# Re-timing of the bias-table copies, x-row loads and row sums across the memory key/value phase, with ordered weight differences in the seven-product class

A Trainium2 kernel in Tile, reviewed for correctness before it was run.

## The reference

~~~python
import math
import jax, jax.numpy as jnp
from jax import lax
import numpy as np
D_MODEL = 2048
BATCH = 1
SEQ = 256
DEPTH = 4
N_MIXERS = 3
EPS = 1e-6
BLOCK = 128
NEG_INF = -1e30
N_BUCKETS = 32
MAX_DISTANCE = 128
N_BIAS_HEADS = 32
MEM_LEN = 256
MEM_HEADS = 4
MEM_HEAD_DIM = 256
MEM_WIDTH = MEM_HEADS * MEM_HEAD_DIM
SELF_WIDTH = D_MODEL
BRANCH_WIDTH = SELF_WIDTH + MEM_WIDTH
A_HEADS = 16
A_Q_LORA = 1536
A_KV_LORA = 512
A_NOPE = 128
A_ROPE = 64
A_V = 128
ROPE_THETA = 10000.0
A_IN = A_Q_LORA + A_KV_LORA + A_ROPE + MEM_WIDTH + BRANCH_WIDTH
B_HEADS = N_BIAS_HEADS
B_KV_HEADS = 4
B_HEAD_DIM = 64
IDX_HEADS = 16
IDX_DIM = 64
IDX_TOPK_MAX = 256
B_IN = (B_HEADS * B_HEAD_DIM + 2 * B_KV_HEADS * B_HEAD_DIM + IDX_HEADS * IDX_DIM
        + IDX_DIM + IDX_HEADS + MEM_WIDTH + BRANCH_WIDTH)
C_HEADS = N_BIAS_HEADS
C_KV_HEADS = 4
C_HEAD_DIM = 64
WINDOW = 128
C_IN = C_HEADS * C_HEAD_DIM + 2 * C_KV_HEADS * C_HEAD_DIM + MEM_WIDTH + BRANCH_WIDTH
N_A = (DEPTH + 2) // 3
N_B = (DEPTH + 1) // 3
N_C = DEPTH // 3
kernel_name = "hybrid_mla_dsa_swa_interleaved"
def _rmsnorm(x, g):
    xf = x.astype(jnp.float32)
    y = xf * lax.rsqrt(jnp.mean(xf * xf, axis=-1, keepdims=True) + EPS)
    return (y * g.astype(jnp.float32)).astype(x.dtype)
def _split(h, sizes):
    offs = [int(v) for v in np.cumsum(sizes)[:-1]]
    return jnp.split(h, offs, axis=-1)
def _rope(x):
    S, d = x.shape[1], x.shape[-1]
    inv = 1.0 / (ROPE_THETA ** (jnp.arange(0, d, 2, dtype=jnp.float32) / d))
    ang = jnp.arange(S, dtype=jnp.float32)[:, None] * inv[None, :]
    if x.ndim == 4:
        ang = ang[:, None, :]
    cos, sin = jnp.cos(ang), jnp.sin(ang)
    xf = x.astype(jnp.float32)
    x1, x2 = xf[..., : d // 2], xf[..., d // 2:]
    return jnp.concatenate([x1 * cos - x2 * sin, x2 * cos + x1 * sin], axis=-1).astype(x.dtype)
def _t5_bucket(rel):
    n = jnp.maximum(rel, 0)
    max_exact = N_BUCKETS // 2
    nf = jnp.maximum(n, 1).astype(jnp.float32)
    large = max_exact + (jnp.log(nf / max_exact) / math.log(MAX_DISTANCE / max_exact)
                         * (N_BUCKETS - max_exact)).astype(jnp.int32)
    large = jnp.minimum(large, N_BUCKETS - 1)
    return jnp.where(n < max_exact, n, large)
def _to_blocks(t):
    B, S = t.shape[0], t.shape[1]
    return t.reshape((B, S // BLOCK, BLOCK) + t.shape[2:]).swapaxes(0, 1)
def _from_blocks(o):
    nb, B = o.shape[0], o.shape[1]
    return o.swapaxes(0, 1).reshape((B, nb * BLOCK) + o.shape[3:])
def _mla_branch(h, w_in, q_norm, w_uq, kv_norm, w_ukv):
    B, S, _ = h.shape
    nb = S // BLOCK
    c_q, c_kv, k_rope, mq, gate = _split(h @ w_in, [A_Q_LORA, A_KV_LORA, A_ROPE, MEM_WIDTH, BRANCH_WIDTH])
    q = (_rmsnorm(c_q, q_norm) @ w_uq).reshape(B, S, A_HEADS, A_NOPE + A_ROPE)
    kv = (_rmsnorm(c_kv, kv_norm) @ w_ukv).reshape(B, S, A_HEADS, A_NOPE + A_V)
    q_nope, q_rope = q[..., :A_NOPE], _rope(q[..., A_NOPE:])
    k_nope, v = kv[..., :A_NOPE], kv[..., A_NOPE:]
    k_rope = _rope(k_rope)
    scale = (A_NOPE + A_ROPE) ** -0.5
    key_idx = jnp.arange(S)
    def block(args):
        qn, qr, start = args
        s = (jnp.einsum('bqhd,bkhd->bhqk', qn, k_nope, preferred_element_type=jnp.float32)
             + jnp.einsum('bqhd,bkd->bhqk', qr, k_rope, preferred_element_type=jnp.float32)) * scale
        causal = (start + jnp.arange(BLOCK))[:, None] >= key_idx[None, :]
        p = jax.nn.softmax(jnp.where(causal, s, NEG_INF), axis=-1)
        return jnp.einsum('bhqk,bkhd->bqhd', p.astype(v.dtype), v)
    o = lax.map(block, (_to_blocks(q_nope), _to_blocks(q_rope), jnp.arange(nb) * BLOCK))
    return _from_blocks(o).reshape(B, S, A_HEADS * A_V), mq, gate
def _dsa_branch(h, w_in, rel_bias):
    B, S, _ = h.shape
    nb = S // BLOCK
    k_top = min(IDX_TOPK_MAX, S // 4)
    G = B_HEADS // B_KV_HEADS
    q, k, v, iq, ik, iw, mq, gate = _split(h @ w_in, [
        B_HEADS * B_HEAD_DIM, B_KV_HEADS * B_HEAD_DIM, B_KV_HEADS * B_HEAD_DIM,
        IDX_HEADS * IDX_DIM, IDX_DIM, IDX_HEADS, MEM_WIDTH, BRANCH_WIDTH])
    q = q.reshape(B, S, B_KV_HEADS, G, B_HEAD_DIM)
    k = k.reshape(B, S, B_KV_HEADS, B_HEAD_DIM)
    v = v.reshape(B, S, B_KV_HEADS, B_HEAD_DIM)
    iq = iq.reshape(B, S, IDX_HEADS, IDX_DIM)
    key_idx = jnp.arange(S)
    gather = jax.vmap(lambda t, i: t[i])
    def block(args):
        qb, iqb, iwb, start = args
        qi = start + jnp.arange(BLOCK)
        dots = jnp.einsum('bqhd,bkd->bqhk', iqb, ik, preferred_element_type=jnp.float32) * IDX_DIM ** -0.5
        score = jnp.einsum('bqhk,bqh->bqk', jax.nn.relu(dots), iwb.astype(jnp.float32)) * IDX_HEADS ** -0.5
        score = jnp.where(qi[:, None] >= key_idx[None, :], score, NEG_INF)
        _, sel = lax.top_k(score, k_top)
        kg = gather(k, sel)
        vg = gather(v, sel)
        rel = qi[None, :, None] - sel
        bias = rel_bias[_t5_bucket(rel)].astype(jnp.float32)
        bias = bias.reshape(B, BLOCK, k_top, B_KV_HEADS, G).transpose(0, 1, 3, 4, 2)
        s = jnp.einsum('bqgjd,bqkgd->bqgjk', qb, kg, preferred_element_type=jnp.float32) * B_HEAD_DIM ** -0.5 + bias
        s = jnp.where((rel >= 0)[:, :, None, None, :], s, NEG_INF)
        p = jax.nn.softmax(s, axis=-1)
        return jnp.einsum('bqgjk,bqkgd->bqgjd', p.astype(vg.dtype), vg)
    o = lax.map(block, (_to_blocks(q), _to_blocks(iq), _to_blocks(iw), jnp.arange(nb) * BLOCK))
    return _from_blocks(o).reshape(B, S, B_HEADS * B_HEAD_DIM), mq, gate
def _swa_branch(h, w_in, sinks, rel_bias):
    B, S, _ = h.shape
    nb = S // BLOCK
    G = C_HEADS // C_KV_HEADS
    q, k, v, mq, gate = _split(h @ w_in, [
        C_HEADS * C_HEAD_DIM, C_KV_HEADS * C_HEAD_DIM, C_KV_HEADS * C_HEAD_DIM, MEM_WIDTH, BRANCH_WIDTH])
    q = q.reshape(B, S, C_KV_HEADS, G, C_HEAD_DIM)
    def band(t):
        tb = t.reshape(B, nb, BLOCK, C_KV_HEADS, C_HEAD_DIM)
        prev = jnp.concatenate([jnp.zeros_like(tb[:, :1]), tb[:, :-1]], axis=1)
        return jnp.concatenate([prev, tb], axis=2).swapaxes(0, 1)
    qi = jnp.arange(BLOCK)
    kj = jnp.arange(2 * BLOCK)
    rel = qi[:, None] + BLOCK - kj[None, :]
    in_window = (rel >= 0) & (rel < WINDOW)
    bias = rel_bias[_t5_bucket(rel)].astype(jnp.float32)
    bias = bias.reshape(BLOCK, 2 * BLOCK, C_KV_HEADS, G).transpose(2, 3, 0, 1)
    sink = sinks.astype(jnp.float32).reshape(C_KV_HEADS, G)[None, :, :, None, None]
    scale = C_HEAD_DIM ** -0.5
    def block(args):
        qb, kb, vb, start = args
        valid = in_window & ((start - BLOCK + kj) >= 0)[None, :]
        s = jnp.einsum('bqgjd,bkgd->bgjqk', qb, kb, preferred_element_type=jnp.float32) * scale + bias
        s = jnp.where(valid, s, NEG_INF)
        m = jnp.maximum(jnp.max(s, axis=-1, keepdims=True), sink)
        e = jnp.exp(s - m)
        p = e / (jnp.sum(e, axis=-1, keepdims=True) + jnp.exp(sink - m))
        return jnp.einsum('bgjqk,bkgd->bqgjd', p.astype(vb.dtype), vb)
    o = lax.map(block, (_to_blocks(q), band(k), band(v), jnp.arange(nb) * BLOCK))
    return _from_blocks(o).reshape(B, S, C_HEADS * C_HEAD_DIM), mq, gate
def _memory_attention(mq, mem_kv):
    B, S, _ = mq.shape
    mk, mv = jnp.split(mem_kv, 2, axis=-1)
    mq = mq.reshape(B, S, MEM_HEADS, MEM_HEAD_DIM)
    mk = mk.reshape(B, -1, MEM_HEADS, MEM_HEAD_DIM)
    mv = mv.reshape(B, -1, MEM_HEADS, MEM_HEAD_DIM)
    s = jnp.einsum('bqhd,bkhd->bhqk', mq, mk, preferred_element_type=jnp.float32) * MEM_HEAD_DIM ** -0.5
    p = jax.nn.softmax(s, axis=-1)
    return jnp.einsum('bhqk,bkhd->bqhd', p.astype(mv.dtype), mv).reshape(B, S, MEM_WIDTH)
def setup_inputs(seed: int = 0) -> dict:
    key = jax.random.key(seed)
    ks = jax.random.split(key, 16)
    nrm = jax.random.normal
    f32 = jnp.float32
    return {
        "x": nrm(ks[0], (BATCH, SEQ, D_MODEL), f32),
        "mem": nrm(ks[1], (BATCH, MEM_LEN, D_MODEL), f32),
        "norm_in": 1.0 + 0.02 * nrm(ks[2], (DEPTH, D_MODEL), f32),
        "final_norm": 1.0 + 0.02 * nrm(ks[3], (D_MODEL,), f32),
        "mem_norm": 1.0 + 0.02 * nrm(ks[4], (D_MODEL,), f32),
        "rel_bias": 0.2 * nrm(ks[5], (N_BUCKETS, N_BIAS_HEADS), f32),
        "w_in_a": nrm(ks[6], (N_A, D_MODEL, A_IN), f32) * D_MODEL ** -0.5,
        "a_q_norm": 1.0 + 0.02 * nrm(ks[7], (N_A, A_Q_LORA), f32),
        "w_uq": nrm(ks[8], (N_A, A_Q_LORA, A_HEADS * (A_NOPE + A_ROPE)), f32) * A_Q_LORA ** -0.5,
        "a_kv_norm": 1.0 + 0.02 * nrm(ks[9], (N_A, A_KV_LORA), f32),
        "w_ukv": nrm(ks[10], (N_A, A_KV_LORA, A_HEADS * (A_NOPE + A_V)), f32) * A_KV_LORA ** -0.5,
        "w_in_b": nrm(ks[11], (N_B, D_MODEL, B_IN), f32) * D_MODEL ** -0.5,
        "w_in_c": nrm(ks[12], (N_C, D_MODEL, C_IN), f32) * D_MODEL ** -0.5,
        "c_sinks": nrm(ks[13], (N_C, C_HEADS), f32),
        "w_mem_kv": nrm(ks[14], (DEPTH, D_MODEL, 2 * MEM_WIDTH), f32) * D_MODEL ** -0.5,
        "w_out": nrm(ks[15], (DEPTH, BRANCH_WIDTH, D_MODEL), f32) * BRANCH_WIDTH ** -0.5,
    }
def reference(x, mem, norm_in, final_norm, mem_norm, rel_bias, w_in_a, a_q_norm, w_uq,
              a_kv_norm, w_ukv, w_in_b, w_in_c, c_sinks, w_mem_kv, w_out):
    mem_n = _rmsnorm(mem, mem_norm)
    for i in range(DEPTH):
        h = _rmsnorm(x, norm_in[i])
        kind, j = i % N_MIXERS, i // N_MIXERS
        if kind == 0:
            self_out, mq, gate = _mla_branch(h, w_in_a[j], a_q_norm[j], w_uq[j], a_kv_norm[j], w_ukv[j])
        elif kind == 1:
            self_out, mq, gate = _dsa_branch(h, w_in_b[j], rel_bias)
        else:
            self_out, mq, gate = _swa_branch(h, w_in_c[j], c_sinks[j], rel_bias)
        mem_out = _memory_attention(mq, mem_n @ w_mem_kv[i])
        y = jnp.concatenate([self_out, mem_out], axis=-1) * jax.nn.silu(gate)
        x = x + y @ w_out[i]
    return _rmsnorm(x, final_norm)
_drawn_inputs = setup_inputs
def setup_inputs(seed=0):
    import zlib
    import numpy as np
    out = dict(_drawn_inputs(seed))
    spreads = {}
    factors = {'norm_in': 3.601,
     'final_norm': 2.943,
     'mem_norm': 8.0,
     'a_q_norm': 8.0,
     'a_kv_norm': 8.0,
     'c_sinks': 5.247}
    for name, (base, spread) in spreads.items():
        noise = np.random.default_rng([zlib.crc32(name.encode()), seed]).standard_normal(out[name].shape)
        drawn = base * np.exp(spread * noise) if base else spread * noise
        out[name] = __import__('jax').numpy.asarray(drawn.astype(out[name].dtype))
    for name, factor in factors.items():
        out[name] = (out[name] * factor).astype(out[name].dtype)
    return out
~~~

## The kernel before

This version passed the check below.

Parts that the change does not touch are left out, as marked.

~~~python
import math
from contextlib import ExitStack
import concourse.bass as bass
import concourse.tile as tile
from concourse import mybir
from concourse._compat import with_exitstack
F32 = mybir.dt.float32
F32R = mybir.dt.float32r
I32 = mybir.dt.int32
AF = mybir.ActivationFunctionType
OP = mybir.AluOpType
AX = mybir.AxisListType
P = 128
S = 256
D = 2048
EPS = 1e-6
NEG = -1e30
TAKEN = -3e38
BIG = 3e38
A_QL, A_KVL, A_ROPE, A_NOPE = 1536, 512, 64, 128
MEMW = 1024
ST = 2
N_TAB = 384
PQ, AUX, WR = 5, 4, 5
IDLE = 9
CAUSAL = [(0, 0), (0, 1), (1, 1)]
BLOCKS = "SPSSPSPS"
@with_exitstack
def kernel_body(ctx: ExitStack, tc: tile.TileContext, a: dict, out: bass.AP,
# ... lines 30 to 32 left out
    cst = ctx.enter_context(tc.tile_pool(name="cst", bufs=1))
    wp = ctx.enter_context(tc.tile_pool(name="wp", bufs=1))
    act = ctx.enter_context(tc.tile_pool(name="act", bufs=1))
    wk = ctx.enter_context(tc.tile_pool(name="wk", bufs=1))
    ps = ctx.enter_context(tc.tile_pool(name="ps", bufs=1, space=bass.MemoryType.PSUM))
    dr = ctx.enter_context(tc.tile_pool(name="dr", bufs=1, space=bass.MemoryType.DRAM))
    def misc(name, dt=F32):
        return ps.tile([P, 512], dt, name=name, tag="mp", bufs=4)
    def tmp(name, n=512, dt=F32):
        return wk.tile([P, n], dt, name=name, tag=f"t{n}", bufs=3)
    def small(name, n, dt=F32, bufs=None):
        return wk.tile([P, n], dt, name=name, tag=f"s{n}" if bufs is None else name,
# ... lines 45 to 54 left out
    def split_in_order(hi, lo, src):
        with ExitStack() as held:
            for ins in behind:
                held.enter_context(tc.issue_after(ins))
            one = copy_act(hi, src)
            two = nc.vector.tensor_sub(lo, src, f32(hi))
        behind[:] = [one.ins, two.ins]
    x = cst.tile([P, 2, D], F32, name="x")
    ident = cst.tile([P, P], F32, name="ident")
    gvec = cst.tile([P, P], F32, name="gvec")
    mT = [act.tile([P, 2, 4, S], F32R, name="mT", tag=f"big{c}") for c in range(4)]
    raw_in = {}
    def features_in(name, tag, bufs, src, c, k0, k1):
        if k0 == 0 and c % 2 == 0:
            raw_in[name, c // 2] = act.tile([P, 2, 4, S], F32, name="raw", tag=tag, bufs=bufs)
# ... lines 70 to 83 left out
    ones = cst.tile([P, P], F32, name="ones")
    nc.vector.memset(ones, 1.0)
    idle = misc("idle")
    for n_ in range(IDLE):
        tc.keep_in_program_order(nc.tensor.matmul(idle[:, :P], ones, ones, start=True, stop=True))
    warm = small("warm", 2)
    nc.vector.memset(warm, 0.0)
    nc.scalar.activation(warm, warm, AF.Exp)
    identr = cst.tile([P, P], F32R, name="identr")
    caus = cst.tile([P, S], F32, name="caus")
    cos = cst.tile([P, 2, A_ROPE], F32, name="cos")
    sin = cst.tile([P, 2, A_ROPE], F32, name="sin")
    nsink = cst.tile([P, 32], F32, name="nsink")
    def x_rows(c):
        cs = slice(c * 1024, (c + 1) * 1024)
        tc.keep_in_program_order(nc.gpsimd.dma_start(
# ... lines 100 to 111 left out
    flat = [dr.tile([32, N_TAB], F32, name=f"flat{v}") for v in range(2)]
    tabs = [[dr.tile([P, 8, N_TAB], F32, name=f"tab{v}{g}") for g in range(4)] for v in range(2)]
    def bias_tables():
        oh = wk.tile([32, N_TAB], F32, name="oh", tag="t512", bufs=3)
        tc.keep_in_program_order(nc.gpsimd.dma_start(oh, a["c_onehot"]))
        rb = wk.tile([32, 32], F32, name="rb", tag="rb", bufs=1)
# ... lines 118 to 120 left out
        room = act.tile([P, 2, 4, S], F32, name="tb", tag="y", bufs=1)
        for v in range(2):
            mk = wk.tile([32, N_TAB], F32, name=f"mk{v}", tag="t512", bufs=3)
# ... lines 124 to 126 left out
            nc.gpsimd.dma_start(flat[v], tb)
    def table_copies(v, g):
        src = bass.AP(tensor=flat[v].tensor, offset=flat[v].offset + g * 8 * N_TAB,
                      ap=[[0, P], [1, 8 * N_TAB]])
# ... lines 131 to 148 left out
    def spread(dst, cols):
        pr = misc("spr")
        for t in range(2):
            dg = wk.tile([P, S], F32, name="dg", tag="e", bufs=4)[:, :P]
# ... lines 153 to 158 left out
    def stage(w, k0, m, cols, feed=None):
        n = cols[1] if len(cols) == 2 else cols[1] * cols[4]
        wr = wp.tile([P, ST * 512], F32, name="wr", tag="wr", bufs=WR)
# ... lines 162 to 177 left out
    def parts_of(wr, n, piece=None, ahead=None):
        wh = wp.tile([P, ST * 512], F32R, name="wh", tag="wh", bufs=3)
        wl = wp.tile([P, ST * 512], F32R, name="wl", tag="wl", bufs=3)
# ... lines 181 to 186 left out
    def accumulators(name):
        return ps.tile([P, 2, 512], F32, name=f"acc_{name}", tag="acc", bufs=2)
    def rows_of_two(y, w, k0, staged):
        accs = [accumulators("wo") for c in range(2)]
        for s in range(0, 4, ST):
# ... lines 192 to 194 left out
            for c in range(2):
                wr, n = staged.pop(0) if staged else stage(w, k0 + s, ST, (c * 512, 512))
                wh, wl = parts_of(wr, ST * n)
                for k in range(ST):
                    at = slice(k * n, (k + 1) * n)
                    for t in range(2):
                        xh, xl = (y[:, v, s + k, t * P:(t + 1) * P] for v in range(2))
                        first, last = s + k == 0, s + k == 3
                        nc.tensor.matmul(accs[c][:, t], xh, wh[:, at], start=first, stop=False)
                        nc.tensor.matmul(accs[c][:, t], xh, wl[:, at], start=False, stop=False)
                        nc.tensor.matmul(accs[c][:, t], xl, wh[:, at], start=False, stop=last)
        return accs
    def late_rows(acc, late, kt, kts, wh, wl, n):
        nc.tensor.matmul(acc[:, 0, :n], late[:, kt], wh, start=kt == 0, stop=False)
        nc.tensor.matmul(acc[:, 0, :n], late[:, kt], wl, start=False, stop=kt == kts - 1)
    def rows_step(acc, xt, s, kts, wh, wl, n, late=None):
        for k in range(ST):
# ... lines 212 to 215 left out
            for t in range(0 if late is None else 1, 2):
                xh, xl = (q[:, v, (s + k) % 4, t * P:(t + 1) * P] for v in range(2))
                first, last = s + k == 0, s + k == kts - 1
                nc.tensor.matmul(acc[:, t, :n], xh, wh[:, at], start=first, stop=False)
                nc.tensor.matmul(acc[:, t, :n], xh, wl[:, at], start=False, stop=False)
                nc.tensor.matmul(acc[:, t, :n], xl, wh[:, at], start=False, stop=last)
    def columns_step(acc, xt, s, kts, wh, wl):
        for k in range(2 * ST):
            kt = s + k
            q = xt[kt // 4]
            first, last = kt == 0, kt == kts - 1
            at = [slice(k * S + j * P, k * S + (j + 1) * P) for j in range(2)]
            for j in range(2):
                nc.tensor.matmul(acc[j], wh[:, at[j]], q[:, :, kt % 4, :], start=first, stop=False)
            for j in range(2):
                nc.tensor.matmul(acc[j][:, 0, :], wl[:, at[j]], q[:, 0, kt % 4, :],
                                 start=False, stop=last)
    def first_two(nm, w, one, two, late=None):
        accs = [accumulators(name) for name, c0, n in (one, two)]
# ... lines 235 to 256 left out
        return accs[0], accs[1] if two[2] == 512 else halves
    def rows_by(xt, kts, w, k0, cols, name, hooks={}, opening=None, between={}, late=None):
        acc = accumulators(name)
        n = cols[1] if len(cols) == 2 else cols[1] * cols[4]
        step = 4 if n <= 256 else ST
        for s in range(0, kts, step):
# ... lines 263 to 267 left out
            wh, wl = parts_of(wr, step * n, n if opening and s < 8 else None,
                              hooks[s][1] if opening and s < 4 else None)
            with ExitStack() as held:
                for f in between.get(s, ()):
                    ins = f()
                    if ins is not None:
                        held.enter_context(tc.issue_after(ins))
                for k in range(step):
                    q = xt[(s + k) // 4]
# ... lines 277 to 279 left out
                    for t in range(0 if late is None else 1, 2):
                        xh, xl = (q[:, v, (s + k) % 4, t * P:(t + 1) * P] for v in range(2))
                        first, last = s + k == 0, s + k == kts - 1
                        nc.tensor.matmul(acc[:, t, :n], xh, wh[:, at], start=first, stop=False)
                        nc.tensor.matmul(acc[:, t, :n], xh, wl[:, at], start=False, stop=False)
                        nc.tensor.matmul(acc[:, t, :n], xl, wh[:, at], start=False, stop=last)
            for f in () if opening else hooks.get(s, ()):
                f()
        return acc
    def columns_by(xt, kts, w, k0, cols, name, hooks={}, apart=False):
# ... lines 290 to 295 left out
        for s in range(0, kts, step):
            wr, n = stage(w, k0 + s, step, cols)
            wh, wl = parts_of(wr, step * n)
            for k in range(step):
                kt = s + k
                q = xt[kt // 4]
                first, last = kt == 0, kt == kts - 1
                at = [slice(k * S + j * P, k * S + (j + 1) * P) for j in range(2)]
                for j in range(2):
                    nc.tensor.matmul(acc[j], wh[:, at[j]], q[:, :, kt % 4, :], start=first, stop=False)
                for j in range(2):
                    nc.tensor.matmul(acc[j][:, 0, :], wl[:, at[j]], q[:, 0, kt % 4, :],
                                     start=False, stop=last)
            for f in hooks.get(s, ()):
                f()
        return acc if apart else whole
    def total(acc):
        z = wk.tile([P, 2, S], F32, name="z", tag="z", bufs=2)
# ... lines 314 to 316 left out
    def head_parts(dst, acc):
        z = wk.tile([P, 2, S], F32, name="zl", tag="z", bufs=2)
        if isinstance(acc, list):
# ... lines 320 to 322 left out
            for d, zj, q in at:
                nc.vector.tensor_sub(zj, q[:, 0, :], f32(d)[:, 0])
                two = nc.vector.tensor_add(d[:, 1], zj, q[:, 1, :])
            return one.ins, two.ins
        one = copy_act(dst[:, 0], acc[:, :, 0, :])
        nc.vector.tensor_sub(z, acc[:, :, 0, :], f32(dst)[:, 0])
        two = nc.vector.tensor_add(dst[:, 1], z, acc[:, :, 1, :])
        return one.ins, two.ins
    class Norm:
        def __init__(self, layer):
# ... lines 333 to 335 left out
        def chunk(self, c):
# ... lines 337 to 339 left out
            else:
                T = act.tile([P, 2, 512], F32, name="xt", tag="aux", bufs=AUX)
# ... lines 342 to 348 left out
            if self.layer:
                raw = raw_tile("xR")[:]
                fetched(raw.rearrange("p (t w) -> p t w", t=8), stored(T), 4, nc.sync.dma_start)
                self.raw.append(raw.rearrange("p (t m b) -> p t m b", m=4, b=32))
        def room(self):
            self.at.append(act.tile([P, 2, 4, S], F32R, name="xT", tag="xT", bufs=4))
        def place(self, c):
# ... lines 356 to 358 left out
            for k in range(4):
# ... lines 360 to 362 left out
                two = nc.vector.scalar_tensor_tensor(lo, self.raw[c][:, :, k], g, f32(hi),
                                                     op0=OP.mult, op1=OP.subtract)
            behind.extend((one.ins, two.ins))
        def finish(self):
            s2 = small("xs2", 2)
# ... lines 368 to 374 left out
            self.half = wk.tile([P, S], F32, name="half", tag="half", bufs=1)
# ... lines 376 to 378 left out
    mk = [[dr.tile([P, 1024], F32, name=f"mk{i}{p}") for p in range(2)] for i in range(depth)]
    mv = [[dr.tile([P, 2, 2, 512], F32R, name=f"mv{i}{p}") for p in range(2)] for i in range(depth)]
    def memory():
        mrstd = cst.tile([P, 2], F32, name="mrstd")
        m16 = cst.tile([P, 2], F32, name="m16")
        mss = small("mss", 8, bufs=2)
        mrow = []
        def rows_in(c):
            q = act.tile([P, 2, 512], F32, name="mrow", tag="pq", bufs=PQ)
            mrow.append(q)
            tc.keep_in_program_order(nc.sync.dma_start(
                q, a["mem"].rearrange("b (t p) d -> p t (b d)", p=P)[:, :, c * 512:(c + 1) * 512]))
# ... lines 391 to 408 left out
        def second(s):
# ... lines 410 to 413 left out
            if s == 12:
                squares(3)
                scales()
                values(0, 0, held.pop())
        def values(i, p_, acc):
            v = [act.tile([P, 2, 512], F32R, name="mv", tag="aux", bufs=AUX) for z in range(2)]
# ... lines 420 to 424 left out
            for z in range(2):
                nc.gpsimd.dma_start(mv[i][p_][:, z], v[z])
        sT = []
        def row_sums(c):
            a_ = act.tile([P, 1024], F32, name="rowsA", tag="pq", bufs=PQ)[:].rearrange(
                "p (g e t b) -> p g e t b", g=2, e=2, t=2)
            z = act.tile([P, 1024], F32, name="rowsS", tag="pq", bufs=PQ)
# ... lines 432 to 437 left out
            nc.vector.tensor_sub(s_[:, 1], s_[:, 0], a11)
            nc.vector.tensor_sub(s_[:, 2], a11, a21)
            nc.vector.tensor_sub(s_[:, 3], a12, s_[:, 1])
            q = act.tile([P, 2, 1024], F32R, name="sT", tag="xT", bufs=4)
            split(q[:, 0], q[:, 1], z)
            sT.append(q[:].rearrange("p v (n g b) -> p v n g b", n=4, g=2))
        class Seven:
            def __init__(self, i):
                self.i, self.w, self.made, self.odd = i, a["w_mem_kv"][i], {}, False
            def sums(self, g):
                wr = [stage(self.w, 2 * g, 1, (MEMW, 1024))[0],
                      act.tile([P, 2048], F32, name="wg", tag="y", bufs=1)[:, :1024] if self.odd else
                      act.tile([P, 1024], F32, name="wg", tag="gT", bufs=1)[:]]
                self.odd = not self.odd
                nc.sync.dma_start(wr[1], self.w[(2 * g + 1) * P:(2 * g + 2) * P, MEMW:])
                b11, b12, b21, b22 = (wr[e][:, n * 512:(n + 1) * 512] for e in range(2) for n in range(2))
                d1 = act.tile([P, 1024], F32, name="w13", tag="pq", bufs=PQ)
                d2 = act.tile([P, 1024], F32, name="w24", tag="pq", bufs=PQ)
                nc.vector.tensor_sub(d1[:, :512], b12, b11)
                nc.vector.tensor_sub(d2[:, :512], b22, d1[:, :512])
                nc.vector.tensor_sub(d2[:, 512:], b21, d2[:, :512])
                last = nc.vector.tensor_sub(d1[:, 512:], b22, b12)
                self.made[g] = b11, wr[1], d1, d2
                return last.ins
            def parts(self, w):
                z = [wk.tile([P, 768], F32R, name="wd", tag=tag, bufs=3)[:, :512] for tag in ("T", "pL")]
                split_in_order(*z, w)
                return z
            def run(self):
                two = [accumulators("st") for z in range(2)]
                four = [misc("st") for z in range(4)]
                bank = {"1": two[0][:, 0], "6": two[0][:, 1], "7": two[1][:, 0], "5": two[1][:, 1],
                        "3": four[0], "4": four[1], "2": four[2], "p": four[3]}
                left = {b: sum({"S": 0 if b == "p" else 3, "P": 6 if b in "234p" else 0}[k] for k in BLOCKS)
                        for b in bank}
                begun = set()
                def product(b, xs, ws):
                    for u, v in ((0, 0), (0, 1), (1, 0)):
                        left[b] -= 1
                        tc.keep_in_program_order(nc.tensor.matmul(
                            bank[b], xs[u], ws[v], start=b not in begun, stop=left[b] == 0))
                        begun.add(b)
                def halves(z):
                    return [[q[:, n * 512:(n + 1) * 512] for q in z] for n in range(2)]
                for g, kind in enumerate(BLOCKS):
                    rows_ = [[[mT[g // 2][:, v, 2 * (g % 2) + e, t * P:(t + 1) * P] for v in range(2)]
                              for e in range(2)] for t in range(2)]
                    if kind == "P":
                        wr = [stage(self.w, 2 * g + e, 1, (MEMW, 1024))[0] for e in range(2)]
                        for e in range(2):
                            z = halves(parts_of(wr[e], 1024))
                            for n in range(2):
                                for t in range(2):
                                    product(("23", "4p")[t][n], rows_[t][e], z[n])
                        continue
                    if g not in self.made:
                        self.sums(g)
                    b11, wr, d1, d2 = self.made.pop(g)
                    s1, s2, s3, s4 = ([sT[g // 2][:, v, n, g % 2] for v in range(2)] for n in range(4))
                    one = self.parts(b11)
                    z = halves(parts_of(wr, 1024))
                    product("1", rows_[0][0], one)
                    product("2", rows_[0][1], z[0])
                    product("3", s4, z[1])
                    z = halves(parts_of(d2, 1024))
                    product("6", s2, z[0])
                    product("4", rows_[1][1], z[1])
                    product("5", s1, self.parts(d1[:, :512]))
                    product("7", s3, self.parts(d1[:, 512:]))
                c_ = [act.tile([P, 2, 512], F32, name="u", tag="pq", bufs=PQ) for z in range(2)]
                copy_act(c_[0][:, 0], bank["1"])
# ... lines 509 to 514 left out
                nc.vector.tensor_add(c_[1][:, 0], c_[1][:, 0], bank["3"])
                nc.vector.tensor_add(c_[1][:, 1], c_[1][:, 1], bank["p"])
                for p_ in range(2):
                    values(self.i, p_, c_[p_])
        def x_features(c):
            features_in("x", "y", 1, a["c_xT"], c, 0, 4)
            features_in("x", "y", 1, a["c_xT"], c + 1, 0, 4)
        held = []
        jobs = [[] for _ in range(8 * depth)]
        for at, job in ((3, bias_tables), (3, lambda: x_rows(0)), (5, lambda: x_rows(1)),
                        (4, lambda: row_sums(0)), (4, lambda: row_sums(1)),
                        (5, lambda: row_sums(2)), (6, lambda: row_sums(3)),
                        (20, lambda: x_features(0)), (22, lambda: nm.chunk(0)), (24, lambda: nm.chunk(1)),
                        (25, lambda: x_features(2)), (26, lambda: nm.chunk(2)), (28, lambda: nm.chunk(3)),
                        (29, nm.finish)):
            jobs[at].append(job)
        for n_, at in enumerate((9, 10, 13, 14, 17, 21, 27, 30)):
            jobs[at].append(lambda n_=n_: table_copies(n_ // 4, n_ % 4))
        seven = {(i, 0) if i < 3 else (2, 1): Seven(i) for i in range(1, depth)}
        turns = [(i, p_) for i in range(depth) for p_ in range(2)]
        for i, p_ in turns:
            w = a["w_mem_kv"][i]
            if True:
                start = i == p_ == 0
                n_ = turns.index((i, p_))
                if (i, p_) in seven:
                    seven[i, p_].run()
                ahead = []
                acc = None if i else rows_by(mT, 16, w, 0, (MEMW + p_ * 512, 512), "mv",
                              {s: [lambda s=s: first(s), lambda k, s=s: early(s + k)]
                               for s in range(0, 16, 2)} if start else {},
                              (lambda k, n: loaded(k // 4, k % 4, k % 4 + n) if k else None) if start else None)
                if start:
                    held.append(acc)
                elif i == 0:
                    values(i, p_, acc)
                def job(at):
                    for f in jobs[4 * n_ + at]:
                        f()
                    jobs[4 * n_ + at] = []
                def first_sums():
                    if n_ + 1 < len(turns) and turns[n_ + 1] in seven:
                        ahead.append(seven[turns[n_ + 1]].sums(0))
                hooks = {k: [lambda k=k: second(k)] for k in range(0, 14, 2)} if start else {
                    s: [lambda at=at: job(at)] for at, s in enumerate((2, 6, 10))}
                hooks[14] = [first_sums]
                acc = rows_by(mT, 16, w, 0, (p_ * 512, 512), "mk", hooks)
                T = act.tile([P, 2, 512], F32, name="mkT", tag="pq", bufs=PQ)
                for t in range(2):
                    rows_ = wk.tile([P, 512], F32, name="mkz", tag="z", bufs=2)
                    copy_act(rows_, acc[:, t], scale=m16[:, t:t + 1])
                    with ExitStack() as last:
                        for ins in ahead:
                            last.enter_context(tc.issue_after(ins))
                        turned(T[:, t], rows_, 4)
                d = mk[i][p_]
                for b in range(4):
                    nc.gpsimd.dma_start(
# ... lines 573 to 575 left out
                if start:
                    late_constants()
                job(3)
        assert not any(jobs)
    def turned(T, rows_, n):
        return nc.vector.transpose(T.rearrange("p (j m b) -> p m j b", j=n, b=32),
                            rows_.rearrange("p (m j b) -> p m j b", j=n, b=32))
    def stored(T):
        size = T.shape[2]
        d = dr.tile([2, P, size], F32, name="placed", tag=f"placed{size}", bufs=4)
# ... lines 586 to 600 left out
    def raw_tile(name):
        return act.tile([P, 1024], F32, name=name, tag="pq", bufs=PQ)
# ... lines 603 to 609 left out
    def gate(nm, w, c0, hooks):
        gT = None
        for h in range(2):
            z = total(columns_by(nm.at, 16, w, 0, (c0 + h * S, S), "g", hooks[h]))
            if gT is None:
                gT = act.tile([P, 4, S], F32, name="gT", tag="gT", bufs=1)
# ... lines 616 to 620 left out
    def gate_by_rows(nm, w, c0, hooks={}, between={}):
        acc = rows_by(nm.at, 16, w, 0, (c0, 512), "gr", hooks, None, between)
        gT = act.tile([P, 8, 4, 32], F32, name="gTr", tag="gT", bufs=1)
        d = dr.tile([2, P, 512], F32, name="turned", tag="turned", bufs=4)
        for t in range(2):
            z = wk.tile([P, 512], F32, name="zg", tag="z", bufs=2)
# ... lines 627 to 630 left out
            T = tmp("gTt")
# ... lines 632 to 638 left out
    def gated(y, o, gT, j):
        yt = wk.tile([P, 512], F32, name="yt", tag="yt", bufs=1)
# ... lines 641 to 648 left out
    def paired(y, o, gT, j):
        def by_rows(q):
            return q.rearrange("p n (t b) -> p t n b", b=32)
        yt = wk.tile([P, 512], F32, name="yt", tag="yt", bufs=1)[:].rearrange("p (t n b) -> p t n b", n=2, b=32)
# ... lines 653 to 656 left out
    class Turn:
        def __init__(self, n, planes, raw=None, room=None):
# ... lines 659 to 662 left out
            if room is None:
                room = wk.tile([P, 768], F32, name="T", tag="T", bufs=3)
            self.T = room[:, :self.size].rearrange("p (m j n b) -> p m j n b", m=m, j=4, n=n)
        def add(self, s, es):
            for t, e in enumerate(es):
                at = [i for i, (k, u) in enumerate(self.planes) if u == t]
                step = at[1] - at[0] if len(at) > 1 else 1
                nc.vector.transpose(self.T[:, at[0]:at[-1] + 1:step, :, s, :], e[:, :len(at) * P].rearrange(
                    "p (m j b) -> p m j b", m=len(at), j=4))
        def send(self):
            m, w, r = len(self.planes), self.w, self.n * 32
            d = dr.tile([m, P, w], F32, name="turn", tag=f"turn{m * w}", bufs=6)
            nc.gpsimd.dma_start(d.rearrange("m p w -> p m w"), self.T.rearrange("p m j n b -> p m (j n b)"))
            if self.raw is None:
                self.raw = wk.tile([P, 768], F32R, name="pL", tag="pL", bufs=3)
# ... lines 678 to 683 left out
        def parts(self):
            n = 512
            pH = wk.tile([P, 768], F32R, name="pH", tag="T", bufs=3)[:, :n]
# ... lines 687 to 689 left out
    class Sums:
        def __init__(self, turns, sums, whole=False):
            self.turns, self.sums, self.whole = turns, sums, whole
        def steps(self, y, gT, hold=False):
# ... lines 694 to 696 left out
            def summed(z):
                last, finish = self.sums(z, y, gT, p_s[z])
                if hold and z == 1:
                    waiting.append(finish)
                else:
                    finish()
                return last
            return [lambda: parts(0), lambda: summed(0), lambda: parts(1), lambda: summed(1)]
    def masked_softmax(score, bias, scale=None, nsk=None):
        es = []
        mn, sm = small("mn", 2), small("sm", 2)
        for b in range(2):
            n = (b + 1) * P
            sp = score(b)
            e = u = wk.tile([P, S], F32, name="u", tag="e", bufs=4)
# ... lines 712 to 721 left out
            else:
                ms = small("ms", 2)
                nc.vector.tensor_mul(ms[:, :1], mn[:, b:b + 1], scale[0][:, b:b + 1])
                nc.scalar.activation(e[:, :n], u[:, :n], AF.Exp, bias=ms[:, :1],
                                     scale=scale[1][:, b:b + 1], accum_out=sm[:, b:b + 1])
            es.append(e)
        r = small("rc", 2)
        if nsk is not None:
# ... lines 730 to 741 left out
    def memory_loads(i, part):
        raw = act.tile([P, 1024], F32R, name="mkr", tag="pq", bufs=PQ)
        v = [act.tile([P, 2, 512], F32R, name="mvr", tag="aux", bufs=AUX) for z in range(2)]
# ... lines 745 to 751 left out
    def memory_project(nm, i, w, mq0, g0, part, steps, deferred, loaded=None, begun=None):
        qT, kT = [], []
        raw, v = loaded or memory_loads(i, part)
        def keys():
            hi = act.tile([P, 1024], F32R, name="mkh", tag="pq", bufs=PQ)
# ... lines 757 to 759 left out
        for h in range(2):
# ... lines 761 to 766 left out
            if h:
                hooks[8] = hooks.get(8, []) + [keys]
            acc = begun if h == 0 and begun is not None else columns_by(
                nm.at, 16, w, 0, (mq0 + part * 512 + h * 256, 256), "mq", hooks)
            q = act.tile([P, 2, 2, S], F32R, name="mqT", tag="pq", bufs=PQ)
            head_parts(q, acc)
            qT.append(q)
        if begun is not None:
            hooks = {4: steps}, {}
        elif deferred:
            hooks = {}, {0: steps[2:3], 4: steps[3:]}
        else:
            hooks = {8: [] if part else steps[1:]}, {}
        return (nm, kT, v, qT), lambda: gate(nm, w, g0 + 2048 + part * 512, hooks)
    def memory_attend(nm, kT, v, qT):
        ws = []
        for h in range(2):
# ... lines 784 to 786 left out
            for b in range(2):
                sp = misc("msp")
                qs = slice(b * P, (b + 1) * P)
                seq = [(qT[h][:, u, k, qs], kT[v_][:, :, 2 * h + k, :])
                       for k in range(2) for u, v_ in ((0, 0), (0, 1), (1, 0))]
                for n_, (l, r_) in enumerate(seq):
                    nc.tensor.matmul(sp[:, :S], l, r_, start=n_ == 0, stop=n_ == len(seq) - 1)
                nc.vector.tensor_reduce(mn[:, b:b + 1], sp[:, :S], AX.X, OP.max, negate=True)
                ms = small("ms", 2)
                nc.vector.tensor_mul(ms[:, :1], mn[:, b:b + 1], nm.col("rstd", b))
                e = wk.tile([P, S], F32, name="e", tag="e", bufs=4)
                nc.scalar.activation(e, sp[:, :S], AF.Exp, bias=ms[:, :1], scale=nm.col("rstd", b),
                                     accum_out=sm[:, b:b + 1])
                es.append(e)
            r = small("rc", 2)
            nc.vector.reciprocal(r, sm)
            for b in range(2):
                normalized(es[b], r[:, b:b + 1], S)
            turn.add(0, es)
            ws.append(turn.send())
        def sums(h, y, gT, p_s):
            pH, pL = p_s
            o = misc("mo")
            for j in range(2):
                c = (2 * h + j) * P
                seq = [(v[z][:, t, c:c + P], p_[:, t * S:(t + 1) * S])
                       for t in range(2) for z, p_ in ((0, pH), (0, pL), (1, pH))]
                for n_, (l, r_) in enumerate(seq):
                    one = nc.tensor.matmul(o[:, j * S:(j + 1) * S], l, r_, start=n_ == 0, stop=n_ == 5)
            return one.ins, lambda: gated(y, o, gT, 2 * h)
        return Sums([ws[:1], ws[1:]], lambda h, y, gT, p_s: sums(h, y, gT, p_s[0]))
    def rope(dst, src, t, n):
        cb = cos[:, t, None, :].to_broadcast([P, n, A_ROPE])
        q = A_ROPE // 2
        rot = wk.tile([P, 4, A_ROPE], F32, name="rot", tag="rot", bufs=1)[:, :n]
# ... lines 822 to 825 left out
    class Latent:
# ... lines 827 to 831 left out
        def first(self):
            nm, w, j = self.nm, self.w, self.j
            self.cT = [act.tile([P, 2, 4, S], F32R, name=f"cT{c}", tag=f"big{c}")
# ... lines 835 to 837 left out
            def q_rows(c, acc):
                T = act.tile([P, 2, 512], F32, name="cqT", tag="pq", bufs=PQ)
                gots.append(raw_tile("cqR")[:].rearrange("p (t m b) -> p t m b", m=4, b=32))
                for t in range(2):
                    rows_ = wk.tile([P, 512], F32, name="cqz", tag="z", bufs=2)
# ... lines 843 to 854 left out
            def q_parts(c):
                for k in range(4):
# ... lines 857 to 859 left out
                    nc.vector.scalar_tensor_tensor(lo, gots[c][:, :, k], g, f32(hi), op0=OP.mult, op1=OP.subtract)
            for c, acc in enumerate(first_two(nm, w, ("cq", 0, 512), ("cq", 512, 512))):
                q_rows(c, acc)
            acc1 = rows_by(nm.at, 16, w, 0, (A_QL, 288), "kva")
            rows_ = act.tile([P, 2, 512], F32, name="ckv", tag="aux", bufs=AUX)
# ... lines 865 to 868 left out
            self.kr = act.tile([P, 2, S], F32R, name="kr", tag="kr", bufs=1)
            T = wk.tile([P, 2, A_ROPE], F32, name="krT", tag="krT", bufs=1)
            for t in range(2):
                copy_act(rows_[:, t, 288:], acc2[:, t, :224], scale=nm.col("rstd", t))
                square_sum(ks[:, t:t + 1], rows_[:, t, :])
                raw = wk.tile([P, S], F32, name="krw", tag="e", bufs=4)
                copy_act(raw[:, :A_ROPE], acc2[:, t, 224:288], scale=nm.col("rstd", t))
                kr = wk.tile([P, 1, A_ROPE], F32, name="krr", tag="krr", bufs=1)
                rope(kr, raw[:, None, :A_ROPE], t, 1)
                turned(T[:, t], kr[:, 0], 2)
            kraw = wk.tile([P, S], F32, name="kraw", tag="krh", bufs=1)
# ... lines 880 to 882 left out
            T = act.tile([P, 2, 512], F32, name="ckT", tag="pq", bufs=PQ)
# ... lines 884 to 888 left out
            q_rows(2, rows_by(nm.at, 16, w, 0, (1024, 512), "cq",
                              {2: [lambda: q_parts(0)], 8: [lambda: q_parts(1)]}))
            self.later = [kv_parts, lambda: q_parts(2)]
            s0 = small("cs0", 2)
            nc.vector.tensor_reduce(s0, ss.rearrange("p (t c) -> p t c", t=2), AX.X, OP.add)
# ... lines 894 to 904 left out
        def project(self, g, steps):
# ... lines 906 to 909 left out
            qr = act.tile([P, 4, S], F32R, name="qrT", tag="aux", bufs=AUX)
            v = [act.tile([P, 2, 512], dt, name="va", tag="aux", bufs=AUX) for dt in (F32R, F32)]
            if g % 2 == 0:
# ... lines 913 to 915 left out
                rows_ = act.tile([P, 2, 512], F32, name="qrz", tag="pq", bufs=PQ)
                for t in range(2):
                    copy_act(rows_[:, t], acc[:, t])
                for z in range(2):
                    T = tmp("qrT")[:].rearrange("p (t w) -> p t w", t=2)
                    for t in range(2):
                        rr = wk.tile([P, 4, A_ROPE], F32, name="qrr", tag="e", bufs=4)
                        rope(rr, rows_[:, t, z * S:(z + 1) * S].rearrange("p (h d) -> p h d", h=4), t, 4)
                        turned(T[:, t], rr.rearrange("p h d -> p (h d)"), 2)
                    self.rotaries.append(stored(T))
            raw = raw_tile("qrR")
            fetched(raw[:].rearrange("p (t w) -> p t w", t=8), self.rotaries.pop(0), 2, nc.gpsimd.dma_start)
            for half in range(2):
                acc = columns_by(self.cT[:3], 12, wq, 0, (g * 768 + half * 384, 2, 192, 0, A_NOPE), "qn",
                                 {} if half else begin)
                q = act.tile([P, 2, 2, S], F32R, name="qn", tag="pq", bufs=PQ)
                ahead = head_parts(q, acc)
                qn.append(q)
            def rotary():
                r4 = raw[:].rearrange("p (t m b) -> p m t b", m=4, b=32)
# ... lines 936 to 940 left out
            for half in range(2):
                acc = columns_by(self.cT[3:], 4, wkv, 0, (g * 1024 + half * 512, 2, 256, 0, A_NOPE), "kn",
                                 apart=half == 1)
                k = act.tile([P, 2, 2, S], F32R, name="kn", tag="pq", bufs=PQ)
# ... lines 945 to 986 left out
    class Grouped:
# ... lines 988 to 993 left out
        def first(self):
            nm, w = self.nm, self.w
            self.late = act.tile([P, 16, P], F32R, name="xL", tag="y", bufs=1) if self.sparse else None
# ... lines 997 to 1000 left out
            self.k = act.tile([P, 4, 2, S], F32R, name="kd", tag="big0")
            kv = act.tile([P, 2048], F32, name="kvs", tag="big3")
# ... lines 1003 to 1006 left out
            T, raw = tmp("kdT")[:].rearrange("p (t w) -> p t w", t=2), act.tile(
# ... lines 1008 to 1019 left out
            self.raw = [act.tile([P, 2048], F32R, name="pz", tag=f"big{1 + z}")[:, :768] for z in range(2)]
        def dup(self, dst, rows_, n):
            s3 = rows_.rearrange("p (g d) -> p g d", g=n)[:, :, None, :].to_broadcast([P, n, 2, 64])
            hl = act.tile([P, 4, 2, 2, 64], F32R, name="hl", tag="pq", bufs=PQ)[:, :n]
            split(hl[:, :, 0], hl[:, :, 1], s3)
            transposed(dst, [hl[:, g, v].rearrange("p a b -> p (a b)") for g in range(n) for v in range(2)])
        def stacked(self, dst, src, sc, n, late=False):
            m = src.shape[0]
            s3 = src.rearrange("p (g d) -> p g d", g=n)
            hl = act.tile([P, 8, 2, 64], F32R, name="hl", tag="pq", bufs=PQ)[:m, :n]
# ... lines 1030 to 1033 left out
        def select(self):
            nm, w = self.nm, self.w
            room = [act.tile([P, 2048], F32R, name="iqT", tag=f"big{1 + z}") for z in range(2)]
            iqT = [[r[:, 1024:1536].rearrange("p (h s) -> p h s", h=8),
                    r[:, :1024].rearrange("p (h s) -> p h s", h=8)] for r in room]
            ikd = act.tile([P, 2, S], F32R, name="ikd", tag="kr", bufs=1)
# ... lines 1040 to 1071 left out
            room = act.tile([P, 4, S], F32, name="sco", tag="gT", bufs=1)
            for b in range(2):
# ... lines 1074 to 1076 left out
                for h in range(16 if b else 8):
# ... lines 1078 to 1082 left out
                    rl = wk.tile([P, S], F32, name="rl", tag="e", bufs=4)
# ... lines 1084 to 1105 left out
        def project(self, g, steps):
            nm, ahead = self.nm, []
            acc = rows_by(nm.at, 16, self.w, 0, (g * 512, 512), "q", {8: steps[:1], 10: steps[1:2]})
            T = [tmp("qT")[:].rearrange("p (t w) -> p t w", t=2) for z in range(2)]
            for t in range(2):
                rows_ = wk.tile([P, 512], F32, name="qz", tag="z", bufs=2)
# ... lines 1112 to 1121 left out
            q = [act.tile([P, 4, S], F32R, name="qS", tag="pq", bufs=PQ) for z in range(2)]
# ... lines 1123 to 1138 left out
        def load_biases(self, g, half):
            bm = act.tile([P, 4, S], F32, name="bm", tag="aux", bufs=AUX)
# ... lines 1141 to 1145 left out
        def attend(self, g, q):
            ws = []
            def one(n_, h):
                def score(b):
                    sp = misc("sp")
# ... lines 1151 to 1183 left out
    def last_out(w, part, y):
        fg = act.tile([P, D], F32, name="fg", tag="big2")
        fn = a["final_norm"]
        nc.gpsimd.dma_start(fg, bass.AP(tensor=fn.tensor, offset=fn.offset, ap=[[0, P], [1, D]]))
        xg = [act.tile([P, D], F32, name="xg", tag=f"big{t}") for t in range(2)]
# ... lines 1189 to 1244 left out
        for c in range(2, 4):
            acc = accumulators("wo0")[:, 0]
            for s in range(0, 4, ST):
                wr, n = stage(w, part * 4 + s, ST, (c * 512, 512))
                q = act.tile([P, 2, 4, S], F32R, name="wk", tag="xT", bufs=4)[:].rearrange(
# ... lines 1250 to 1271 left out
    for i in range(depth):
# ... lines 1273 to 1280 left out
        mixer.begin = begin
        def w_out(part, y, last, chunks=range(4), between={}):
            accs = rows_of_two(y, a["w_out"][i], part * 4, staged) if not last and 0 in chunks else []
            for c in chunks:
# ... lines 1285 to 1291 left out
        for part in (4, 0, 1, 2, 3, 5):
# ... lines 1293 to 1306 left out
            y = act.tile([P, 2, 4, S], F32R, name="y", tag="big3" if part == 5 else "y", bufs=1)
# ... lines 1308 to 1355 left out
_INS = ["x", "mem", "final_norm", "rel_bias", "w_in_a", "w_uq", "w_ukv", "w_in_b", "w_in_c",
# ... lines 1357 to 1363 left out
def kernel(**inputs):
# ... lines 1365 to 1371 left out
    for name, v in [(n, inputs[n]) for n in _INS] + list(_constants().items()) + list(_features_first(inputs).items()):
        v = _np.ascontiguousarray(v)
        arrays[f"in_{name}_dram"] = v
        args[name] = nc.dram_tensor(f"in_{name}_dram", v.shape, _mybir.dt.from_np(v.dtype),
                                    kind="ExternalInput").ap()
    out = nc.dram_tensor("out_0_dram", (1, S, D), _mybir.dt.float32, kind="ExternalOutput").ap()
# ... lines 1378 to 1382 left out
~~~

## The change

The change spreads background transfers more evenly over the memory phase. Some bias-table copies and both x-row loads leave the per-turn job list and are issued from inside the seven-product runs, through a `between` table keyed by block. The first two row sums move forward into the value projection of turn (0, 1). The weight differences of each `sums` call are also chained behind those of the previous call, so that the vector queue takes them in a steady order.

~~~diff
--- before.py
+++ after.py
@@ -443,8 +443,9 @@
             sT.append(q[:].rearrange("p v (n g b) -> p v n g b", n=4, g=2))
         class Seven:
             def __init__(self, i):
                 self.i, self.w, self.made, self.odd = i, a["w_mem_kv"][i], {}, False
+                self.last = []
             def sums(self, g):
                 wr = [stage(self.w, 2 * g, 1, (MEMW, 1024))[0],
                       act.tile([P, 2048], F32, name="wg", tag="y", bufs=1)[:, :1024] if self.odd else
                       act.tile([P, 1024], F32, name="wg", tag="gT", bufs=1)[:]]
@@ -452,19 +453,23 @@
                 nc.sync.dma_start(wr[1], self.w[(2 * g + 1) * P:(2 * g + 2) * P, MEMW:])
                 b11, b12, b21, b22 = (wr[e][:, n * 512:(n + 1) * 512] for e in range(2) for n in range(2))
                 d1 = act.tile([P, 1024], F32, name="w13", tag="pq", bufs=PQ)
                 d2 = act.tile([P, 1024], F32, name="w24", tag="pq", bufs=PQ)
-                nc.vector.tensor_sub(d1[:, :512], b12, b11)
-                nc.vector.tensor_sub(d2[:, :512], b22, d1[:, :512])
-                nc.vector.tensor_sub(d2[:, 512:], b21, d2[:, :512])
-                last = nc.vector.tensor_sub(d1[:, 512:], b22, b12)
+                with ExitStack() as held:
+                    for ins in self.last:
+                        held.enter_context(tc.issue_after(ins))
+                    nc.vector.tensor_sub(d1[:, :512], b12, b11)
+                    nc.vector.tensor_sub(d2[:, :512], b22, d1[:, :512])
+                    low = nc.vector.tensor_sub(d2[:, 512:], b21, d2[:, :512])
+                    high = nc.vector.tensor_sub(d1[:, 512:], b22, b12)
                 self.made[g] = b11, wr[1], d1, d2
-                return last.ins
+                self.last = [low.ins, high.ins]
+                return high.ins
             def parts(self, w):
                 z = [wk.tile([P, 768], F32R, name="wd", tag=tag, bufs=3)[:, :512] for tag in ("T", "pL")]
                 split_in_order(*z, w)
                 return z
-            def run(self):
+            def run(self, between):
                 two = [accumulators("st") for z in range(2)]
                 four = [misc("st") for z in range(4)]
                 bank = {"1": two[0][:, 0], "6": two[0][:, 1], "7": two[1][:, 0], "5": two[1][:, 1],
                         "3": four[0], "4": four[1], "2": four[2], "p": four[3]}
@@ -479,8 +484,10 @@
                         begun.add(b)
                 def halves(z):
                     return [[q[:, n * 512:(n + 1) * 512] for q in z] for n in range(2)]
                 for g, kind in enumerate(BLOCKS):
+                    for f in between.get(g, ()):
+                        f()
                     rows_ = [[[mT[g // 2][:, v, 2 * (g % 2) + e, t * P:(t + 1) * P] for v in range(2)]
                               for e in range(2)] for t in range(2)]
                     if kind == "P":
                         wr = [stage(self.w, 2 * g + e, 1, (MEMW, 1024))[0] for e in range(2)]
@@ -520,30 +527,31 @@
             features_in("x", "y", 1, a["c_xT"], c, 0, 4)
             features_in("x", "y", 1, a["c_xT"], c + 1, 0, 4)
         held = []
         jobs = [[] for _ in range(8 * depth)]
-        for at, job in ((3, bias_tables), (3, lambda: x_rows(0)), (5, lambda: x_rows(1)),
-                        (4, lambda: row_sums(0)), (4, lambda: row_sums(1)),
-                        (5, lambda: row_sums(2)), (6, lambda: row_sums(3)),
-                        (20, lambda: x_features(0)), (22, lambda: nm.chunk(0)), (24, lambda: nm.chunk(1)),
+        def copy(n_):
+            return lambda: table_copies(n_ // 4, n_ % 4)
+        for at, job in ((3, bias_tables), (4, lambda: row_sums(2)), (5, lambda: row_sums(3)),
+                        (12, copy(1)), (20, lambda: x_features(0)), (21, copy(4)),
+                        (22, lambda: nm.chunk(0)), (24, lambda: nm.chunk(1)), (25, copy(5)),
                         (25, lambda: x_features(2)), (26, lambda: nm.chunk(2)), (28, lambda: nm.chunk(3)),
-                        (29, nm.finish)):
+                        (29, nm.finish), (29, copy(6)), (31, copy(7))):
             jobs[at].append(job)
-        for n_, at in enumerate((9, 10, 13, 14, 17, 21, 27, 30)):
-            jobs[at].append(lambda n_=n_: table_copies(n_ // 4, n_ % 4))
+        asides = [{3: [copy(0)], 5: [lambda: x_rows(0)]}, {3: [copy(2)], 5: [lambda: x_rows(1)]}, {3: [copy(3)]}]
         seven = {(i, 0) if i < 3 else (2, 1): Seven(i) for i in range(1, depth)}
         turns = [(i, p_) for i in range(depth) for p_ in range(2)]
         for i, p_ in turns:
             w = a["w_mem_kv"][i]
             if True:
                 start = i == p_ == 0
                 n_ = turns.index((i, p_))
                 if (i, p_) in seven:
-                    seven[i, p_].run()
+                    seven[i, p_].run(asides[i - 1])
                 ahead = []
                 acc = None if i else rows_by(mT, 16, w, 0, (MEMW + p_ * 512, 512), "mv",
                               {s: [lambda s=s: first(s), lambda k, s=s: early(s + k)]
-                               for s in range(0, 16, 2)} if start else {},
+                               for s in range(0, 16, 2)} if start else {
+                                  4 * c: [lambda c=c: row_sums(c)] for c in range(2)},
                               (lambda k, n: loaded(k // 4, k % 4, k % 4 + n) if k else None) if start else None)
                 if start:
                     held.append(acc)
                 elif i == 0:
~~~

## The check

The check is the build for the chip, then a run in the instruction-level simulator with its race detector on. The run must end, and the outputs must be finite and agree with the reference within bounds. The ways it can end:

A. it passes
B. a data race: two accesses to the same memory (SBUF, PSUM or DRAM) that nothing orders, a PSUM bank conflict among them
C. a semaphore race: a wait that different increments can meet, or an increment or clear that is not ordered with a wait and can change what the wait sees
D. deadlock or hang: instructions wait on each other for ever, whether the build finds the cycle, the simulator stops, or the run times out
E. NaN or inf turns up in an output or on the way
F. wrong values: finite, but they differ from the reference by more than the check allows
G. a read of memory that was never written or still holds another tile's data, or an access out of bounds
H. the build refuses the kernel: no space, an operand or instruction that the hardware rules do not allow, or a check of the builder such as low-precision accumulation
I. the chip stops the program with an error

## The review, before the run

**Job list.** With depth 4 the turns are n_ = 0..7. The start turn runs only `job(3)`, and every other turn runs slots 4n_ to 4n_+3. The remaining entries 3, 4, 5, 12, 20, 21, 22, 24, 25, 26, 28, 29 and 31 are all reached, so `assert not any(jobs)` holds. That assert does not cover `asides`.

**Row sums.** `row_sums(0)` and `row_sums(1)` are hooks at s = 0 and 4 of the `mv` pass of turn (0, 1), where the step is 2, so both fire. `row_sums(2)` and `row_sums(3)` follow at jobs 4 and 5. `sT` is appended in the order 0, 1, 2, 3, and all four are made before `first_sums` at hook 14. They take four `xT` slots as before. The `mrow` users of `pq` precede them in code. Safe.

**Ordered subtractions.** `self.last` holds instructions of an earlier `sums` call of the same object. Each new edge therefore points from later code to earlier code on the vector engine. These edges agree with the order in which `w13` and `w24` take `pq` slots, so no cycle is visible. The arithmetic is unchanged.

**x rows.** `x_rows(0)` and `x_rows(1)` now run at block 5 of the runs at turns n_ = 2 and 4. The first visible use is `nm.chunk(0)` at slot 22 (n_ = 5), which comes later. Safe.

**Shared `y` and `gT` slots.** `wg` still alternates between them. `bias_tables` stays at slot 3 and `x_features(0)` at slot 20. Nothing here changes.

**PSUM.** The `between` callbacks issue DMAs only. The eight banks of `run` and their start/stop counts are untouched.

**Table copies: the place that deserves the least trust.** `tabs` has eight DRAM tiles, one for each v in 0..1 and g in 0..3. `copy(n_)` fills `tabs[n_ // 4][n_ % 4]`, so all of 0..7 must run.
- The job list supplies copies 1, 4, 5, 6 and 7.
- `asides[0]`, `asides[1]` and `asides[2]` are meant to supply copies 0, 2 and 3.

The lookup is `seven[i, p_].run(asides[i - 1])`, where `i` is the turn's layer. The dictionary is `{(i, 0) if i < 3 else (2, 1): Seven(i) ...}`, so its keys are (1, 0), (2, 0) and (2, 1). `Seven(3)` sits under (2, 1), where the loop's `i` is 2. The calls are:
- turn (1, 0): `asides[0]`, which runs copy 0 and `x_rows(0)`;
- turn (2, 0): `asides[1]`, which runs copy 2 and `x_rows(1)`;
- turn (2, 1): `asides[1]` again, which repeats copy 2 and `x_rows(1)`.

`asides[2]` is never selected, so `table_copies(0, 3)` never runs. The index should have come from the object's own layer, `seven[i, p_].i - 1`.

The repeats are harmless. They write the same bytes again, before slot 22 and before any residual update of `x`.

The omission is not harmless. Nothing else shown fills `tabs[0][3]`; the old loop over `enumerate((9, 10, 13, 14, 17, 21, 27, 30))` did. `load_biases(g, half)` fetches a `bm` tile for each group g = 0..3, and the grouped mixer that uses variant 0 must fetch group 3. That DMA reads a DRAM tile with no writer.

The build or the simulator may object to the read itself. Otherwise the bytes are NaN, and they pass through the biased scores into the softmax. The root event is a read of never-written memory. A NaN report is the main alternative form. Finite wrong values are unlikely, because this tile has its own name and shares no slot with older data.

Chances: A 3%, B 1%, C 1%, D 3%, E 23%, F 3%, G 61%, H 4%, I 1%.

Forecast: G

## The result

The version produced NaN or inf.

~~~text
NonfiniteError: tab03_107 has 131072 nan elements, 100%
~~~

## The repair

A later version passed the same check. Against the failing version:

~~~diff
--- before.py
+++ after.py
@@ -539,19 +539,19 @@
         asides = [{3: [copy(0)], 5: [lambda: x_rows(0)]}, {3: [copy(2)], 5: [lambda: x_rows(1)]}, {3: [copy(3)]}]
         seven = {(i, 0) if i < 3 else (2, 1): Seven(i) for i in range(1, depth)}
         turns = [(i, p_) for i in range(depth) for p_ in range(2)]
         for i, p_ in turns:
             w = a["w_mem_kv"][i]
             if True:
                 start = i == p_ == 0
                 n_ = turns.index((i, p_))
                 if (i, p_) in seven:
-                    seven[i, p_].run(asides[i - 1])
+                    seven[i, p_].run(asides.pop(0))
                 ahead = []
                 acc = None if i else rows_by(mT, 16, w, 0, (MEMW + p_ * 512, 512), "mv",
                               {s: [lambda s=s: first(s), lambda k, s=s: early(s + k)]
                                for s in range(0, 16, 2)} if start else {
                                   4 * c: [lambda c=c: row_sums(c)] for c in range(2)},
                               (lambda k, n: loaded(k // 4, k % 4, k % 4 + n) if k else None) if start else None)
                 if start:
                     held.append(acc)
                 elif i == 0:
~~~

## Why

The fault is in the choice of list for each run: `seven[i, p_].run(asides[i - 1])`. `asides` has three entries, which carry `copy(0)`, `copy(2)` and `copy(3)`. The index uses `i`, the layer of the turn. The dictionary is built by `{(i, 0) if i < 3 else (2, 1): Seven(i) for i in range(1, depth)}`. With `depth` 4 its keys are (1, 0), (2, 0) and (2, 1), and the object `Seven(3)` is run early, in a turn whose layer is 2.

The calls count out as follows:
- turn (1, 0): `asides[0]`, so copy 0 and `x_rows(0)`;
- turn (2, 0): `asides[1]`, so copy 2 and `x_rows(1)`;
- turn (2, 1): `asides[1]` again, so copy 2 and `x_rows(1)` a second time.

No key has `i` equal to 3, so `asides[2]` is never read. The job list supplies copies 1, 4, 5, 6 and 7. Copy 3 is `table_copies(3 // 4, 3 % 4)`, that is `table_copies(0, 3)`, and it is never issued. `assert not any(jobs)` cannot notice, because `asides` is outside `jobs`.

The tile meant for that copy is named by `name=f"tab{v}{g}"`, so v = 0 and g = 3 give `tab03`. The message names it: `tab03_107 has 131072 nan elements, 100%`. The tile holds no older data. The simulator fills memory that was never written with NaN.

The count helps to place the event. The whole tile has 128 × 8 × 384 = 393216 elements. The `bm` tile of `load_biases`, `[P, 4, S]`, has 128 × 4 × 256 = 131072. The figure fits the region read for one `bm` tile, so the check most likely fired on that read, before any score or softmax used those bytes. The DMA line in `load_biases` is left out, so this last step is an inference.

The repair changes one line, to `seven[i, p_].run(asides.pop(0))`. The three runs come in the order (1, 0), (2, 0), (2, 1), and each takes the next entry. Copy 3 is now issued at block 3 of the run in turn (2, 1), and every table is copied once. This cures the fault: the missing write is issued, and no check is relaxed. It also removes the repeated copy 2 and the repeated `x_rows(1)`.

The repair leaves the rest of the change as it was: the `self.last` ordering in `sums`, the moved `row_sums` and the new slots in the job list. The later version passed with them, so they did not cause this failure. Whether the repeated transfers would have done harm by themselves is not settled; no run isolates them.

## On a chip

The code supports real harm: no transfer ever fills `tabs[0][3]`, so the mixer that reads it would add whatever that DRAM held to the scores of eight heads. The NaN comes from the simulator's fill; nothing shown says what those bytes would be on a chip, so the result could be finite and wrong instead of NaN.

## The review in hindsight

The review named the cause: `asides[2]` is never selected, copy 3 never runs, and `tabs[0][3]` is read without a writer. It even gave an index that would repair it. It then chose G, with E as the second choice at 23%.

The step that went wrong is "A NaN report is the main alternative form." The root event was rightly named as a read of never-written memory, but the review gave most weight, without support, to such a read being reported as something other than NaN. The bytes of this DRAM tile were never written, and the simulator fills such bytes with NaN. By the review's own remark this tile "has its own name and shares no slot with older data", so the read meets that fill, and in this run the message reports it as NaN.

There is a smaller flaw. The review had the NaN "pass through the biased scores into the softmax", while the tool named the table itself.

## What to carry to other kernels

When work moves from one schedule into a second one, list every item by number and count that each is issued exactly once; a check that the first list is empty says nothing about the second. When a list is indexed by a loop variable, write out the values the variable takes at the calls that really happen, especially where a dictionary key puts an object in another trip than its own number. In this run, a fresh DRAM tile whose only write was dropped, and which was then read, showed up as NaN under that tile's name.
